# A change to a kernel

A Trainium2 kernel in Tile for eight cores. Each change is traced through the code before it is run; then its result is given, and at the end why.

## The inputs

From the reference program:

~~~python
D_MODEL = 1024
BATCH = 1
SEQ = 1024
DEPTH = 2
N_META = 16
N_MIXERS = 2
RMS_EPS = 1e-6
MLA_HEADS = 8
QK_NOPE = 128
QK_ROPE = 64
V_HEAD = 128
Q_LORA = 384
KV_LORA = 256
MLA_WIDTH = MLA_HEADS * V_HEAD
ROPE_BASE = 10000.0
Q_BLOCK = 128
MASK_VALUE = -1e30
LRU_WIDTH = 1024
LRU_BLOCKS = 4
LRU_BLOCK = LRU_WIDTH // LRU_BLOCKS
CONV_WIDTH = 4
LRU_C = 8.0
kernel_name = 'mla_rglru_interleaved_hybrid'
_drawn_inputs = setup_float32
def setup_float32(seed: int = 0) -> dict:
    key = jax.random.key(0)
    ks = jax.random.split(key, 24)
    n_a = (DEPTH + 1) // 2
    n_b = DEPTH // 2
    d = D_MODEL
    f32 = jnp.float32
    def nrm(k, shape, fan_in):
        return jax.random.normal(k, shape, f32) * (fan_in ** -0.5)
    def gain(k, shape):
        return 1.0 + 0.01 * jax.random.normal(k, shape, f32)
    a_in_cols = Q_LORA + KV_LORA + QK_ROPE + MLA_WIDTH
    u0 = jax.random.uniform(ks[17], (n_b, LRU_WIDTH), f32, minval=0.9, maxval=0.999)
    s0 = u0 ** (1.0 / LRU_C)
    lam = jnp.log(s0) - jnp.log1p(-s0)
    return {
        'x': jax.random.normal(ks[0], (BATCH, SEQ, d), f32),
        'meta_tokens': jax.random.normal(ks[1], (N_META, d), f32),
        'a_norm_g': gain(ks[2], (n_a, d)),
        'a_w_in': nrm(ks[3], (n_a, d, a_in_cols), d),
        'a_q_norm_g': gain(ks[4], (n_a, Q_LORA)),
        'a_kv_norm_g': gain(ks[5], (n_a, KV_LORA)),
        'a_w_uq': nrm(ks[6], (n_a, Q_LORA, MLA_HEADS * (QK_NOPE + QK_ROPE)), Q_LORA),
        'a_w_ukv': nrm(ks[7], (n_a, KV_LORA, MLA_HEADS * (QK_NOPE + V_HEAD)), KV_LORA),
        'a_w_out': nrm(ks[8], (n_a, MLA_WIDTH, d), MLA_WIDTH),
        'b_norm_g': gain(ks[9], (n_b, d)),
        'b_w_in': nrm(ks[10], (n_b, d, 2 * LRU_WIDTH), d),
        'b_conv_w': nrm(ks[11], (n_b, CONV_WIDTH, LRU_WIDTH), CONV_WIDTH),
        'b_conv_b': 0.01 * jax.random.normal(ks[12], (n_b, LRU_WIDTH), f32),
        'b_w_rg': nrm(ks[13], (n_b, LRU_BLOCKS, LRU_BLOCK, LRU_BLOCK), LRU_BLOCK),
        'b_b_rg': 0.01 * jax.random.normal(ks[14], (n_b, LRU_WIDTH), f32),
        'b_w_ig': nrm(ks[15], (n_b, LRU_BLOCKS, LRU_BLOCK, LRU_BLOCK), LRU_BLOCK),
        'b_b_ig': 0.01 * jax.random.normal(ks[16], (n_b, LRU_WIDTH), f32),
        'b_lam': lam,
        'b_w_out': nrm(ks[18], (n_b, LRU_WIDTH, d), LRU_WIDTH),
        'final_norm_g': gain(ks[19], (d,)),
    }
def setup_float32(seed=0):
    import zlib
    import numpy as np
    out = dict(_drawn_inputs(seed))
    spreads = {}
    factors = {'a_norm_g': 8.0,
     'a_q_norm_g': 8.0,
     'a_kv_norm_g': 8.0,
     'b_norm_g': 40.448,
     'b_b_rg': 64.0,
     'b_b_ig': 64.0,
     'final_norm_g': 181.113,
     'b_conv_b': 41.364}
    for name, (base, spread) in spreads.items():
        noise = np.random.default_rng([zlib.crc32(name.encode()), seed]).standard_normal(out[name].shape)
        drawn = base * np.exp(spread * noise) if base else spread * noise
        out[name] = __import__('jax').numpy.asarray(drawn.astype(out[name].dtype))
    for name, factor in factors.items():
        out[name] = (out[name] * factor).astype(out[name].dtype)
    return out
def setup_inputs():
    return {k: jnp.asarray(v).astype(jnp.bfloat16) for k, v in setup_float32(0).items()}
~~~

## The kernel

This version passes the check below. Parts that the changes do not touch are left out, as marked.

~~~python
from contextlib import ExitStack
import numpy as np
from concourse import mybir, bass
from concourse.libnrt import PhysicalAddress, get_dma_mask_from_physical, logical_to_physical_core_id
BF = mybir.dt.bfloat16
F16 = mybir.dt.float16
F32 = mybir.dt.float32
ALU = mybir.AluOpType
AF = mybir.ActivationFunctionType
AX = mybir.AxisListType
G = [list(range(8))]
ALLAX = ("core_a", "core_b", "hbm")
W = 144
EPS = 1e-6
SC = 192.0 ** -0.5
def input_shard_spec():
    return {
        "a_w_uq": (None, None, ALLAX),
        "a_w_ukv": (None, None, ALLAX),
    }
def _rope_rows(pos):
    inv = 10000.0 ** (-np.arange(0, 64, 2, dtype=np.float64) / 64)
    ang = np.outer(inv, pos.astype(np.float64))
    c, s = np.cos(ang), np.sin(ang)
    cos = np.concatenate([c, c], 0)
    sin = np.concatenate([-s, s], 0)
    return cos, sin
# ... lines 28 to 52 left out
def kernel(tc, ins, outs):
# ... lines 54 to 60 left out
    V, S, P, T, D = nc.vector, nc.scalar, nc.gpsimd, nc.tensor, nc.sync
    with tc.sbuf_pool(name="sb", bufs=1) as sb, tc.sbuf_pool(name="wk", bufs=2) as wk, \
            tc.psum_pool(name="ps", bufs=1) as ps:
        def st(shape, dt, name):
            return sb.tile(shape, dt, name=name)
        paS = ExitStack()
        pa = paS.enter_context(tc.sbuf_pool(name="pa", bufs=1))
        def sA(shape, dt, name):
            return pa.tile(shape, dt, name=name)
        def sB(shape, dt, name):
            return pb_.tile(shape, dt, name=name)
        def psS():
            return ps.tile([128, 1024], F32, name="pS", tag="pS", bufs=3)
        def psX():
            return ps.tile([128, 512], F32, name="pX", tag="pX", bufs=1)
        def psT():
            return ps.tile([128, 1024], F16, name="pT", tag="pT", bufs=1)
        rot = [0]
        def psG():
            rot[0] += 1
            return psS() if rot[0] % 4 else psX()
        def behind(load, trig):
            tc.add_manual_dep(load.ins, trig.ins.name, SYNC, reason="bulk load behind the exchange")
        onr = st([128, W], F16, "onr")
        P.memset(onr[:], 1.0)
        wz = st([128, 512], BF, "wz")
        V.memset(wz[:], 0.0)
        def warm(n):
            pw = psX()
            for _ in range(n):
                T.matmul(pw[:], lhsT=wz[:, 0:128], rhs=wz[:], start=True, stop=True)
        warm(18)
        class Act:
            users, cur = [], None
            def __getattr__(self, n):
                return getattr(nc.scalar, n)
            def activation(self, out, in_, func, **k):
                r = nc.scalar.activation(out, in_, func, **k)
                if func in (AF.Ln, AF.Exp, AF.Tanh, AF.Sqrt):
                    tc.add_manual_dep(r.ins, Act.cur.ins.name, NOSYNC, reason="act table")
                    Act.users.append(r)
                return r
            def table(self, name):
                r = nc.scalar.preload_act_table_set(name)
                for u in Act.users:
                    tc.add_manual_dep(r.ins, u.ins.name, NOSYNC, reason="act table")
                Act.users, Act.cur = [], r
        S = Act()
        SYNC = mybir.DependencyInfo(mybir.DependencyClass.Sync, mybir.DependencyReason.DATA)
        NOSYNC = mybir.DependencyInfo(mybir.DependencyClass.NoSync, mybir.DependencyReason.DATA)
        epc = st([128, 8], F32, "epc")
        for i_, v_ in enumerate((1024 * EPS, 384 * EPS, 256 * EPS, float(np.log(32.0)), EPS)):
            V.memset(epc[:, i_:i_ + 1], v_)
        def rsqrt(dst, src, e, b=None):
            S.activation(dst, src, AF.Ln, bias=epc[:, e:e + 1])
            if b is None:
                S.activation(dst, dst, AF.Exp, scale=-0.5)
            else:
                S.activation(dst, dst, AF.Exp, scale=-0.5, bias=epc[:, b:b + 1])
        pid = nc.sync.partition_id()
# ... lines 121 to 125 left out
        S.dma_start(out=xh[32:48, :], in_=ins["meta_tokens"][:, :])
        S.dma_start(out=wina[:, 0:4, 384:704], in_=wina_v[:, 0:4, 384:704])
        x = ins["x"]
        D.dma_start(out=xs[:], in_=x[0, bass.ds(pid * 128, 128), :])
        pc = st([128, 330], F16, "pc")
        D.dma_start(out=xh[0:16, :], in_=x[0, bass.ds((pid * 128 + 1008) % 1024, 16), :])
# ... lines 132 to 137 left out
        rows = {}
        def prow(tile, eng, ti, names):
            off = 0
            for nm, n in names:
                src = ins[nm]
                if nm == "b_conv_w":
                    src = src.rearrange("o j (k p) -> (o j k) p", p=128)
                else:
                    src = src.rearrange("o (k p) -> (o k) p", p=128)
                eng.dma_start(out=tile[off:off + n, :], in_=src)
                rows[nm] = (ti, off, n)
                off += n
        prow(prm, P, 0, [("a_norm_g", 8), ("a_q_norm_g", 3), ("a_kv_norm_g", 2)])
        S.dma_start(out=ca[:], in_=ca_d[:, :])
        S.table("natural_log_exp_and_others")
        D.dma_start(out=pc[:], in_=pc_d[bass.ds(pid, 1), :, :].rearrange("o p c -> p (o c)"))
        prow(prm2, P, 1, [("b_norm_g", 8), ("b_conv_w", 32), ("b_conv_b", 8), ("b_lam", 8)])
        P.memset(brow[:], 0.0)
        P.dma_start(out=brow[0:1, 0:1024], in_=ins["b_b_rg"][:, :])
        P.dma_start(out=brow[0:1, 1024:2048], in_=ins["b_b_ig"][:, :])
        D.dma_start(out=wina[:, 4:8, 384:704], in_=wina_v[:, 4:8, 384:704])
        D.dma_start(out=wina[:, :, 0:384], in_=wina_v[:, :, 0:384])
        wukv = sA([128, 2, 256], BF, "wukv")
        D.dma_start(out=wukv[:], in_=ins["a_w_ukv"].rearrange("o (k p) n -> p (o k) n", p=128))
        wuq = sA([128, 3, 256], BF, "wuq")
        D.dma_start(out=wuq[:, :, 0:192], in_=ins["a_w_uq"].rearrange("o (k p) n -> p (o k) n", p=128))
        qt = sA([128, 1040], F16, "qt")
        D.dma_start(out=qt[:], in_=qt_d[:, :])
        D.dma_start(out=wina[:, :, 704:1088], in_=wina_v[:, :, 704:1088])
        D.dma_start(out=wina[:, :, 1088:1472], in_=wina_v[:, :, 1088:1472])
# ... lines 168 to 170 left out
        wrg = st([128, 8, 256], BF, "wrg")
        wig = st([128, 8, 256], BF, "wig")
        identb = ca[:, 0:128]
# ... lines 174 to 176 left out
        is0 = st([128, 1], F32, "is0")
# ... lines 178 to 182 left out
        prmT2 = st([128, 128], F32, "prmT2")
        def pcol(nm):
            t, o, n = rows[nm]
            return (prmT, prmT2)[t][:, o:o + n]
# ... lines 187 to 192 left out
        for o, e_ in ((128, V), (192, P)):
            e_.tensor_copy(wkr[:, :, o:o + 32], wina[:, :, 672:704])
            e_.tensor_copy(wkr[:, :, o + 32:o + 64], wina[:, :, 640:672])
        junk = st([128, 1024], BF, "junk")
# ... lines 197 to 210 left out
        ga = pcol("a_norm_g")
        def groups(n):
            k = 0
            while k < n:
                yield k, min(3, n - k)
                k += 3
        def gview(pt, n):
            return pt[:, 0:n * W].rearrange("p (k t) -> p k t", t=W)
        for k0, n in groups(8):
# ... lines 220 to 226 left out
        def latent(cols, w, nt):
            pt = psG()
            for i in range(nt):
                for k in range(8):
                    T.matmul(pt[:, i * W:(i + 1) * W], lhsT=w[:, k, cols + i * 128:cols + (i + 1) * 128], rhs=hnT[:, k, :],
                             start=(k == 0), stop=(k == 7))
            return pt
        def latnorm(pt, n, dst, gcol, dim):
            sq = wk.tile([128, 3, W], BF, name="sq")
            S.activation(sq[:, 0:n, :], gview(pt, n), AF.Square)
            pb = psX()
            for i in range(n):
                T.matmul(pb[:, 0:W], lhsT=ones, rhs=sq[:, i, :], start=(i == 0), stop=(i == n - 1))
            rs = wk.tile([128, W], F32, name="rs")
            rsqrt(rs[:], pb[:, 0:W], {384: 1, 256: 2}[dim])
            for i in range(n):
                V.scalar_tensor_tensor(lat[:, dst + i, :], pt[:, i * W:(i + 1) * W], gqs[:, gcol + i:gcol + i + 1], rs[:], ALU.mult, ALU.mult)
# ... lines 244 to 247 left out
        ALLG = dict(replica_groups=G, shared_outs=[gatk[:], gatq[:]], sems=2)
# ... lines 249 to 256 left out
        with tc.collective(**ALLG) as cc:
# ... lines 258 to 260 left out
            nq = cc.remote_dma_broadcast_einops(gatq[:], latq, remote_sem=cc.sems[1], repeat="R p f -> S p R f")
            cc.wait_inc(cc.sems[0], nk, acquire=[gatk[:]])
            cc.wait_inc(cc.sems[1], nq, acquire=[gatq[:]])
        tq = cc.triggers[-1]
        behind(D.dma_start(out=wina[:, :, 1472:1728], in_=wina_v[:, :, 1472:1728]), tq)
        behind(D.dma_start(out=wouta[:], in_=ins["a_w_out"].rearrange("o (k p) n -> p (o k) n", p=128)), tq)
        behind(D.dma_start(out=winb[:, :, 0:1024], in_=winb_v[:, :, 0:1024]), tq)
        behind(D.dma_start(out=wrg[:], in_=ins["b_w_rg"].rearrange("o g (kk p) j -> p (o g kk) j", p=128)), tq)
        behind(D.dma_start(out=wig[:], in_=ins["b_w_ig"].rearrange("o g (kk p) j -> p (o g kk) j", p=128)), tq)
# ... lines 270 to 276 left out
        convd = st([128, 32, 128], BF, "convd")
        cw = pcol("b_conv_w")
        for j in range(4):
            P.tensor_tensor(convd[:, 8 * j:8 * j + 8, :], identb.unsqueeze(1).to_broadcast([128, 8, 128]),
                            cw[:, 8 * j:8 * j + 8].unsqueeze(2).to_broadcast([128, 8, 128]), ALU.mult)
        S.table("exp_and_others")
        gsil = sA([128, 8, W], F16, "gsil")
        def gmm(k0, n, pt=None):
            pt = psG() if pt is None else pt
            for i in range(n):
                for k in range(8):
                    c = 704 + (k0 + i) * 128
                    T.matmul(pt[:, i * W:(i + 1) * W], lhsT=wina[:, k, c:c + 128], rhs=hnT[:, k, :], start=(k == 0), stop=(k == 7))
            return k0, n, pt
        def gsilu(k0, n, pt):
            th = wk.tile([128, 3, W], F32, name="th")
            S.activation(th[:, 0:n, :], gview(pt, n), AF.Tanh, scale=0.5)
            V.tensor_scalar(th[:, 0:n, :], th[:, 0:n, :], 0.5, 0.5, ALU.mult, ALU.add)
            V.tensor_tensor(gsil[:, k0:k0 + n, :], gview(pt, n), th[:, 0:n, :], ALU.mult)
        gsilu(*gmm(0, 3))
        gsilu(*gmm(3, 3))
        gk = gatk[:].rearrange("p r (k t) -> p r k t", t=W)
        gq = gatq[:].rearrange("p r (k t) -> p r k t", t=W)
        qn = sA([128, 1152], F16, "qn")
        qr = sA([128, 1152], F16, "qr")
        kn = sA([128, 1040], F16, "kn")
        kr = sA([128, 1040], F16, "kr")
        P.memset(qn[:, 0:112], 0.0)
        P.memset(qr[:, 0:112], 0.0)
        vv = sA([128, 9, 129], F16, "vv")
        P.memset(vv[:, :, 128:129], 1.0)
        prob = [sA([128, 1152], F16, f"prob{i}") for i in range(4)]
        for p_ in prob:
            P.memset(p_[:, 0:112], 0.0)
        probm = sA([128, 768], F16, "probm")
        P.memset(probm[:], 0.0)
        gm = sA([128, 2, 128], F16, "gm")
        P.memset(gm[:], 0.0)
        orh = sA([128, 8, 128], F16, "orh")
        P.memset(orh[:], 0.0)
        V.tensor_copy(gm[:, :, 112:128], gk[:, 0, 0:2, 0:16])
        V.tensor_copy(kr[:, 0:16], gk[:, 0, 2, 0:16])
        V.tensor_copy(kr[:, 16:1040].rearrange("p (r t) -> p r t", t=128), gk[:, :, 2, 16:W])
        for c in range(2):
            pt = psG()
            for i in range(2):
                T.matmul(pt[:, 0:512], lhsT=wukv[:, i, 0:128], rhs=gk[:, 4 * c:4 * c + 4, i, 16:W], start=(i == 0), stop=(i == 1))
            S.copy(kn[:, 16 + 512 * c:16 + 512 * c + 512], pt[:, 0:512])
        for c in range(3):
            pt = psG()
            bl = range(1 + 4 * c, min(9, 5 + 4 * c)) if c < 2 else [0]
            for n_, b in enumerate(bl):
                for i in range(2):
                    l = gm[:, i, :] if b == 0 else gk[:, b - 1, i, 16:W]
                    T.matmul(pt[:, n_ * 128:(n_ + 1) * 128], lhsT=l, rhs=wukv[:, i, 128:256], start=(i == 0), stop=(i == 1))
            nb = len(bl)
            V.tensor_copy(vv[:, bl[0]:bl[0] + nb, 0:128], pt[:, 0:nb * 128].rearrange("p (b d) -> p b d", d=128))
        pm = psG()
        for i in range(2):
            T.matmul(pm[:, 0:16], lhsT=wukv[:, i, 0:128], rhs=gk[:, 0, i, 0:16], start=(i == 0), stop=(i == 1))
        S.copy(kn[:, 0:16], pm[:, 0:16])
        def qproj(c):
            pt = psG()
            for i in range(3):
                T.matmul(pt[:, 0:512], lhsT=wuq[:, i, 0:128], rhs=gq[:, 4 * c:4 * c + 4, i, 16:W], start=(i == 0), stop=(i == 2))
            S.copy(qn[:, 128 + 512 * c:128 + 512 * c + 512], pt[:, 0:512])
            pt = psG()
            for i in range(3):
                T.matmul(pt[:, 0:512], lhsT=wuq[:, i, 128:256], rhs=gq[:, 4 * c:4 * c + 4, i, 16:W], start=(i == 0), stop=(i == 2))
            V.tensor_tensor(qr[:, 128 + 512 * c:128 + 512 * c + 512], pt[:, 0:512], qt[:, 16 + 512 * c:16 + 512 * c + 512], ALU.mult)
        ob = sA([128, 9, 128], F16, "ob")
        grp = [[8], [7], [6], [5], [4], [3], [0, 1, 2]]
        mxs, exps = {}, {}
        def smm(t):
            sS = psS()
            mx = wk.tile([128, 12], F32, name="mx", bufs=5)
            mxs[t] = mx
            exps[t] = []
            if len(grp[t]) > 1:
                pr, off, poff = probm, 0, 0
            else:
                pr, off, poff = prob[t % 4], 0, 0
            reds = []
            for n_, i in enumerate(grp[t]):
                K = 16 + 128 * i
                ql_ = qn[:, 128 * i:128 * i + 128]
                qr_ = qr[:, 128 * i:128 * i + 128]
                d0 = K - 128 if i else 0
                chunks = []
                o = 16 if K > 1024 else 0
                if o:
                    chunks.append((0, 16, ps.tile([128, 512], F32, name="pTx", tag="pT", bufs=1)[:, 0:16]))
# ... lines 369 to 371 left out
                for (a, b, sv) in chunks:
                    m0, m1 = max(a, d0), min(b, K)
                    hasm = m1 > m0
                    T.matmul(sv, lhsT=ql_, rhs=kn[:, a:b], start=True, stop=False)
                    T.matmul(sv, lhsT=qr_, rhs=kr[:, a:b], start=False, stop=not hasm)
                    if hasm:
                        mk = ca[:, 128 + m0 - d0:128 + m1 - d0] if i else ca[:, 384:400]
                        T.matmul(sv[:, m0 - a:m1 - a], lhsT=identb, rhs=mk, start=False, stop=True)
                reds += [sv for (_, _, sv) in chunks]
                exps[t].append((n_, pr[:, poff + 112 + o:poff + 112 + K], sS[:, off:off + K - o]))
# ... lines 382 to 386 left out
            for ci, sv in enumerate(reds):
                V.tensor_reduce(mx[:, ci:ci + 1], sv, AX.X, ALU.max)
            if len(grp[t]) > 1:
                V.tensor_scalar(mx[:, 4:4 + n], mx[:, 0:n], -SC, None, ALU.mult)
                return
            if n == 3:
                V.tensor_tensor(mx[:, 0:1], mx[:, 0:1], mx[:, 1:2], ALU.max)
            if n == 1:
                V.tensor_scalar(mx[:, 4:5], mx[:, 0:1], -SC, None, ALU.mult)
            else:
                V.tensor_scalar(mx[:, 4:5], mx[:, 0:1], mx[:, n - 1:n], -SC, ALU.max, ALU.mult)
        def sexp(t):
            for n_, dst, src in exps[t]:
                S.activation(dst, src, AF.Exp, bias=mxs[t][:, 4 + n_:5 + n_], scale=SC)
        def transp(t):
            nb = sum(i + 1 for i in grp[t])
            pr = probm if len(grp[t]) > 1 else prob[t % 4]
            pts = wk.tile([128, 1152], F16, name="pts", bufs=3)
            banks = [(0, min(8, nb), psT())]
            if nb > 8:
                banks.append((8, nb, ps.tile([128, 1024], F16, name="pXt", tag="pX", bufs=1)))
# ... lines 408 to 410 left out
            for c0, c1, pT in banks:
                V.tensor_copy(pts[:, c0 * 128:c1 * 128], pT[:, 0:(c1 - c0) * 128])
            return pts
        def pv(t, pts):
            mx = mxs[t]
            n = len(grp[t])
            po = psX()
            c = 0
            for n_, i in enumerate(grp[t]):
                for b in range(i + 1):
                    T.matmul(po[:, n_ * 129:(n_ + 1) * 129], lhsT=pts[:, c * 128:(c + 1) * 128], rhs=vv[:, b, :], start=(b == 0), stop=(b == i))
                    c += 1
            p3 = po[:, 0:n * 129].rearrange("p (n d) -> p n d", d=129)
            V.reciprocal(mx[:, 8:8 + n], p3[:, :, 128])
            if n == 1:
                i = grp[t][0]
                r = S.activation(ob[:, i, :], po[:, 0:128], AF.Copy, scale=mx[:, 8:9])
                Act.users.append(r)
                return r
            return V.tensor_tensor(ob[:, 0:3, :], p3[:, :, 0:128], mx[:, 8:8 + n].unsqueeze(2).to_broadcast([128, n, 128]), ALU.mult)
        def steps():
            prev = None
            for t in range(7):
                pts = transp(t)
                if prev is not None:
                    pv(t - 1, prev)
                if t + 3 < 7:
                    smm(t + 3)
                    sexp(t + 3)
                prev = pts
            return pv(6, prev)
        with tc.manual_schedule(engines={mybir.EngineType.PE, mybir.EngineType.DVE, mybir.EngineType.Activation}):
            qproj(1)
            qproj(0)
            pm = psX()
            for i in range(3):
                T.matmul(pm[:, 16:32], lhsT=wuq[:, i, 0:128], rhs=gq[:, 0, i, 0:16], start=(i == 0), stop=(i == 2))
# ... lines 448 to 456 left out
            sexp(2)
            last = steps()
            gsilu(*gmm(6, 2))
        orx = sA([128, 8, 128], F16, "orx")
        with tc.collective(replica_groups=G, shared_outs=[orx[:], orh[96:128]], sems=1) as cc:
            n1 = cc.remote_dma_broadcast_einops(orx[:], ob[:, 1:9, :], remote_sem=cc.sems[0], rearrange="R p S f -> S p R f")
            n2 = cc.remote_dma_broadcast_einops(orh[96:128], ob[96:128, 0:8, :], remote_sem=cc.sems[0], rearrange="R p S f -> S p R f")
            cc.wait_inc(cc.sems[0], n1 + n2, acquire=[orx[:], orh[96:128]])
        behind(D.dma_start(out=winb[:, :, 1024:2048], in_=winb_v[:, :, 1024:2048]), cc.triggers[-1])
        S.table("natural_log_exp_and_others")
        yT = sA([128, 8, W], F16, "yT")
        for k0, n in groups(8):
            pt = psG()
            for i in range(n):
                k = k0 + i
                T.matmul(pt[:, i * W + 16:(i + 1) * W], lhsT=orx[:, k, :], rhs=id16[:], start=True, stop=True)
                T.matmul(pt[:, i * W:i * W + 16], lhsT=orh[:, k, :], rhs=id16[:, 112:128], start=True, stop=True)
            V.tensor_tensor(yT[:, k0:k0 + n, :], gview(pt, n), gsil[:, k0:k0 + n, :], ALU.mult)
        hg = st([128, 8, W], BF, "hg")
        h1b = st([128, 8, 128], BF, "h1b")
        sq1 = sA([128, 8, W], BF, "sq1")
        for k0, n in groups(8):
            pt = psG()
            for i in range(n):
                k = k0 + i
                o = slice(i * W, (i + 1) * W)
                for r in range(8):
                    T.matmul(pt[:, o], lhsT=wouta[:, r, k * 128:(k + 1) * 128], rhs=yT[:, r, :], start=(r == 0), stop=False)
                T.matmul(pt[:, i * W + 16:(i + 1) * W], lhsT=xs[:, k * 128:(k + 1) * 128], rhs=identb, start=False, stop=False)
                T.matmul(pt[:, i * W:i * W + 16], lhsT=xh[:, k * 128:(k + 1) * 128], rhs=pc[:, 288:304], start=False, stop=True)
            pv = gview(pt, n)
            V.tensor_tensor(hg[:, k0:k0 + n, :], pv, gb32[:, k0:k0 + n].unsqueeze(2).to_broadcast([128, n, W]), ALU.mult)
            S.activation(sq1[:, k0:k0 + n, :], pv, AF.Square)
            S.copy(h1b[:, k0:k0 + n, :], pv[:, :, 16:W])
        lam = pcol("b_lam")
        l1 = st([128, 8], F32, "l1")
        l2 = st([128, 8], F32, "l2")
        l3 = st([128, 8], F32, "l3")
        l4 = st([128, 8], F32, "l4")
        sp2 = st([128, 8], F32, "sp2")
        sp0 = V.scalar_tensor_tensor(l1[:], lam, -1.0, lam, ALU.mult, ALU.min)
        tc.add_manual_dep(sp0.ins, last.ins.name, NOSYNC, reason="after the attention")
        S.activation(l1[:], l1[:], AF.Exp)
        V.tensor_scalar(l2[:], l1[:], 1.0, None, ALU.add)
        S.activation(l3[:], l2[:], AF.Ln)
        V.tensor_scalar(l4[:], l2[:], 1.0, None, ALU.is_equal)
        V.tensor_tensor(l3[:], l3[:], l4[:], ALU.add)
        V.scalar_tensor_tensor(l2[:], l2[:], 1.0, l4[:], ALU.subtract, ALU.add)
        V.reciprocal(l2[:], l2[:])
        V.tensor_tensor(l3[:], l3[:], l2[:], ALU.mult)
        V.tensor_tensor(l3[:], l3[:], l1[:], ALU.mult)
        V.tensor_scalar(l4[:], lam, -1.0, 0.0, ALU.mult, ALU.max)
        V.tensor_tensor(l3[:], l3[:], l4[:], ALU.add)
        V.tensor_scalar(sp2[:], l3[:], 4.0, None, ALU.mult)
        pb = psX()
        for k in range(8):
            T.matmul(pb[:, 0:W], lhsT=ones, rhs=sq1[:, k, :], start=(k == 0), stop=(k == 7))
        rs1 = st([128, W], F32, "rs1")
        rsqrt(rs1[:], pb[:, 0:W], 0)
        S.table("exp_and_others")
        paS.close()
        paS = ExitStack()
        pb_ = paS.enter_context(tc.sbuf_pool(name="pb", bufs=1, reuse_waits="tile"))
        woutb = sB([128, 8, 1024], BF, "woutb")
        gfin = sB([128, 1024], BF, "gfin")
        D.dma_start(out=woutb[:], in_=ins["b_w_out"].rearrange("o (k p) n -> p (o k) n", p=128))
        D.dma_start(out=gfin[:], in_=ins["final_norm_g"][:].partition_broadcast(128))
        up = sB([128, 8, 3 + W], F16, "up")
        P.memset(up[:, :, 0:3], 0.0)
        zer = sB([128, 128], F32, "zer")
        P.memset(zer[:], 0.0)
        gs2 = sB([128, 8, 128], BF, "gs2")
        og = sB([128, 8, 1024], BF, "og")
        P.memset(og[:], 0.0)
        def rsb(n):
            return rs1[:].unsqueeze(1).to_broadcast([128, n, W])
        def ugroup(k0, n):
            pt = psG()
            for i in range(n):
                for k in range(8):
                    c = (k0 + i) * 128
                    T.matmul(pt[:, i * W:(i + 1) * W], lhsT=winb[:, k, c:c + 128], rhs=hg[:, k, :], start=(k == 0), stop=(k == 7))
            V.tensor_tensor(up[:, k0:k0 + n, 3:3 + W], gview(pt, n), rsb(n), ALU.mult)
        def ggroup(h):
            pt = psG()
            for i in range(4):
                for k in range(8):
                    c = 1024 + (4 * h + i) * 128
                    T.matmul(pt[:, i * 128:(i + 1) * 128], lhsT=winb[:, k, c:c + 128], rhs=hg[:, k, 16:W], start=(k == 0), stop=(k == 7))
            gz = wk.tile([128, 4, 128], F32, name="gz")
            V.scalar_tensor_tensor(gz[:], pt[:, 0:512].rearrange("p (k t) -> p k t", t=128), 0.5,
                                   rs1[:, 16:W].unsqueeze(1).to_broadcast([128, 4, 128]), ALU.mult, ALU.mult)
            th = wk.tile([128, 4, 128], F32, name="thg")
            S.activation(th[:], gz[:], AF.Tanh)
            V.scalar_tensor_tensor(gs2[:, 4 * h:4 * h + 4, :], th[:], 1.0, gz[:], ALU.add, ALU.mult)
        for k0, n in groups(8):
            ugroup(k0, n)
        ggroup(0)
        uc = sB([128, 8, W], F16, "uc")
        cb = pcol("b_conv_b")
        for k0, n in groups(8):
            pt = psG()
            for i in range(n):
                k = k0 + i
                for j in range(4):
                    T.matmul(pt[:, i * W:(i + 1) * W], lhsT=convd[:, 8 * j + k, :], rhs=up[:, k, j:j + W], start=(j == 0), stop=(j == 3))
            V.tensor_tensor(uc[:, k0:k0 + n, :], gview(pt, n), cb[:, k0:k0 + n].unsqueeze(2).to_broadcast([128, n, W]), ALU.add)
        zz = sB([128, 8, W], F32, "zz")
        aa = sB([128, 8, W], F32, "aa")
        thi = sB([128, 8, W], F16, "thi")
        tt = sB([128, 8, W], F32, "tt")
        bb = sB([128, 8, W], F32, "bb")
        sr = sB([128, 8], F32, "sr")
        def gates(w, off, k0, n):
            pt = psG()
            for i in range(n):
                m = k0 + i
                g_ = m // 2
                for kk in range(2):
                    T.matmul(pt[:, i * W:(i + 1) * W], lhsT=w[:, 2 * g_ + kk, (m % 2) * 128:(m % 2) * 128 + 128], rhs=uc[:, 2 * g_ + kk, :],
                             start=(kk == 0), stop=False)
                T.matmul(pt[:, i * W:(i + 1) * W], lhsT=brow[:, off + m * 128:off + (m + 1) * 128], rhs=onr[:], start=False, stop=True)
            return pt
        for k0, n in groups(8):
            pt = gates(wrg, 0, k0, n)
            thr = wk.tile([128, 3, W], F32, name="thr")
            S.activation(thr[:, 0:n, :], gview(pt, n), AF.Tanh, scale=0.5)
            V.scalar_tensor_tensor(zz[:, k0:k0 + n, :], thr[:, 0:n, :], 1.0, sp2[:, k0:k0 + n].unsqueeze(2).to_broadcast([128, n, W]), ALU.add, ALU.mult)
            S.activation(tt[:, k0:k0 + n, :], zz[:, k0:k0 + n, :], AF.Tanh, scale=0.5)
            S.activation(aa[:, k0:k0 + n, :], zz[:, k0:k0 + n, :], AF.Exp, scale=-1.0)
        ggroup(1)
        for k0, n in groups(8):
            pt = gates(wig, 1024, k0, n)
            S.activation(thi[:, k0:k0 + n, :], gview(pt, n), AF.Tanh, scale=0.5)
            V.scalar_tensor_tensor(bb[:, k0:k0 + n, :], thi[:, k0:k0 + n, :], 1.0, uc[:, k0:k0 + n, :], ALU.add, ALU.mult)
        V.tensor_reduce(sr[:], zz[:, :, 16:W], AX.X, ALU.add)
        stat = sB([128, 16], F32, "stat")
        S.activation(stat[:, 0:8], sr[:], AF.Exp, scale=-1.0)
        S.table("sqrt_and_others")
        hh = sB([128, 8, W], F32, "hh")
        cu = sB([128, 8, 128], F32, "cu")
        for k0, n in groups(8):
            kk = slice(k0, k0 + n)
            sq_ = wk.tile([128, 3, W], F32, name="sqt")
            S.activation(sq_[:, 0:n, :], tt[:, kk, :], AF.Sqrt, scale=0.25)
            V.scalar_tensor_tensor(sq_[:, 0:n, :], aa[:, kk, :], 1.0, sq_[:, 0:n, :], ALU.add, ALU.mult)
            P.memset(sq_[:, 0:n, 0:1], 0.5)
            P.tensor_scalar(sq_[:, 0:n, 0:16], sq_[:, 0:n, 0:16], is0[:, 0:1], None, ALU.mult)
            V.tensor_tensor(bb[:, kk, :], bb[:, kk, :], sq_[:, 0:n, :], ALU.mult)
            for m in range(k0, k0 + n):
                V.tensor_tensor_scan(hh[:, m, :], aa[:, m, :], bb[:, m, :], 0.0, ALU.mult, ALU.add)
        V.tensor_copy(stat[:, 8:16], hh[:, :, W - 1:W].rearrange("p m o -> p (m o)"))
        gst = sB([128, 8, 16], F32, "gst")
        with tc.collective(replica_groups=G, shared_outs=[gst[:]], sems=1) as cc:
            n = cc.remote_dma_broadcast_einops(gst[:], stat[:], remote_sem=cc.sems[0], repeat="R p f -> S p R f")
            cc.wait_inc(cc.sems[0], n, acquire=[gst[:]])
        for m in range(8):
            V.tensor_tensor_scan(cu[:, m, :], aa[:, m, 16:W], zer[:], 1.0, ALU.mult, ALU.add)
        gA = gst[:, :, 0:8].rearrange("p r m -> p m r")
        gH = gst[:, :, 8:16].rearrange("p r m -> p m r")
        a2 = sB([128, 8, 8], F32, "a2")
        h2 = sB([128, 8, 8], F32, "h2")
        v64 = lambda o: pc[:, o:o + 8].unsqueeze(1).to_broadcast([128, 8, 8])
        V.tensor_tensor(a2[:], gA, v64(304), ALU.mult)
        V.tensor_tensor(a2[:], a2[:], v64(312), ALU.add)
        V.tensor_tensor(h2[:], gH, v64(320), ALU.mult)
        cs = sB([128, 8, 8], F32, "cs")
        V.tensor_tensor_scan(cs[:].rearrange("p m r -> p (m r)"), a2[:].rearrange("p m r -> p (m r)"),
                             h2[:].rearrange("p m r -> p (m r)"), 0.0, ALU.mult, ALU.add)
        y2 = sB([128, 8, 128], BF, "y2")
        po = psS()
        for k in range(8):
            T.matmul(po[:, k * 128:(k + 1) * 128], lhsT=h1b[:, k, :], rhs=identb, start=(k % 4 == 0), stop=False, skip_group_check=True)
        for m in range(8):
            V.scalar_tensor_tensor(cu[:, m, :], cu[:, m, :], cs[:, m, 7:8], hh[:, m, 16:W], ALU.mult, ALU.add)
            V.tensor_tensor(y2[:, m, :], cu[:, m, :], gs2[:, m, :], ALU.mult)
            for c in range(2):
                T.matmul(po[:, c * 512:(c + 1) * 512], lhsT=y2[:, m, :], rhs=woutb[:, m, c * 512:(c + 1) * 512], start=False, stop=(m == 7), skip_group_check=True)
        ss2 = sB([128, 2], F32, "ss2")
        pg = sB([128, 1024], F32, "pg")
        S.activation(junk[:], po[:], AF.Square, accum_out=ss2[:, 0:1])
        V.tensor_tensor(pg[:], po[:], gfin[:], ALU.mult)
        S.activation(ss2[:, 1:2], ss2[:, 0:1], AF.Sqrt, scale=1.0 / 1024, bias=epc[:, 4:5])
        V.reciprocal(ss2[:, 1:2], ss2[:, 1:2])
        ow = sB([128, 1024], BF, "ow")
        V.tensor_scalar(ow[:], pg[:], ss2[:, 1:2], None, ALU.mult)
        outr = out[0].rearrange("(r p) f -> p r f", p=128)
        with tc.collective(replica_groups=G, shared_outs=[og[:]], sems=2) as cc:
            for arm in tc.SwitchCoreId([mybir.EngineType.Pool], n=256):
                lg = arm.logical
                rk = lg % 8
                ph = logical_to_physical_core_id(lg - lg % 8, arm.node_id_4, trn_type="TRN2")
                dst = PhysicalAddress.from_phys(ph)
                mask = get_dma_mask_from_physical(arm.pa.phys, ph)
                cc.remote_dma(og[:, rk, :], ow[:], remote_sem=cc.sems[rk // 4], pid=dst.pnc, routing_id=arm.pa.rid, dma_engine_mask=mask)
                if rk == 0:
                    for h in range(2):
                        total = 0
                        for q in range(4 * h, 4 * h + 4):
                            pq_ = logical_to_physical_core_id(lg - lg % 8 + q, arm.node_id_4, trn_type="TRN2")
                            total += bin(get_dma_mask_from_physical(pq_, ph)).count("1")
                        cc.wait_inc(cc.sems[h], total, acquire=[og[:, 4 * h:4 * h + 4, :]])
        D.dma_start(out=outr[:, 0:4], in_=og[:, 0:4])
        S.dma_start(out=outr[:, 4:8], in_=og[:, 4:8])
        paS.close()
~~~

## The check

Each version is built for the chip and then run in the instruction-level simulator with its race detector on. The run must end, and the outputs must be finite and agree with the reference within bounds. A version can fail by a data race, a semaphore race, a deadlock, NaN or inf, wrong values, a read of memory that it has not written, or a refusal by the build. The simulator fills memory that was never written with NaN and refuses most reads of bytes that still belong to an earlier tile. Tile gives a tile its slot at its first write; tiles of one tag take their slots in the order in which the code first writes them, while other ready work may be reordered; a deadlock over slots is found when the kernel is built.

## Change 1, to the kernel above

~~~diff
--- before.py
+++ after.py
@@ -471,7 +471,7 @@
                 k = k0 + i
                 T.matmul(pt[:, i * W + 16:(i + 1) * W], lhsT=orx[:, k, :], rhs=id16[:], start=True, stop=True)
                 T.matmul(pt[:, i * W:i * W + 16], lhsT=orh[:, k, :], rhs=id16[:, 112:128], start=True, stop=True)
-            V.tensor_tensor(yT[:, k0:k0 + n, :], gview(pt, n), gsil[:, k0:k0 + n, :], ALU.mult)
+            ylast = V.tensor_tensor(yT[:, k0:k0 + n, :], gview(pt, n), gsil[:, k0:k0 + n, :], ALU.mult)
         hg = st([128, 8, W], BF, "hg")
         h1b = st([128, 8, 128], BF, "h1b")
         sq1 = sA([128, 8, W], BF, "sq1")
@@ -495,7 +495,7 @@
         l4 = st([128, 8], F32, "l4")
         sp2 = st([128, 8], F32, "sp2")
         sp0 = V.scalar_tensor_tensor(l1[:], lam, -1.0, lam, ALU.mult, ALU.min)
-        tc.add_manual_dep(sp0.ins, last.ins.name, NOSYNC, reason="after the attention")
+        tc.add_manual_dep(sp0.ins, ylast.ins.name, NOSYNC, reason="after the attention")
         S.activation(l1[:], l1[:], AF.Exp)
         V.tensor_scalar(l2[:], l1[:], 1.0, None, ALU.add)
         S.activation(l3[:], l2[:], AF.Ln)
@@ -526,7 +526,7 @@
         zer = sB([128, 128], F32, "zer")
         P.memset(zer[:], 0.0)
         gs2 = sB([128, 8, 128], BF, "gs2")
-        og = sB([128, 8, 1024], BF, "og")
+        og = sB([128, 2, 8, 512], BF, "og")
         P.memset(og[:], 0.0)
         def rsb(n):
             return rs1[:].unsqueeze(1).to_broadcast([128, n, W])
@@ -537,36 +537,38 @@
                     c = (k0 + i) * 128
                     T.matmul(pt[:, i * W:(i + 1) * W], lhsT=winb[:, k, c:c + 128], rhs=hg[:, k, :], start=(k == 0), stop=(k == 7))
             V.tensor_tensor(up[:, k0:k0 + n, 3:3 + W], gview(pt, n), rsb(n), ALU.mult)
+        ENG = {mybir.EngineType.PE, mybir.EngineType.DVE, mybir.EngineType.Activation}
+        gz = sB([128, 8, 128], F32, "gz")
+        thg = sB([128, 8, 128], F32, "thg")
+        uc = sB([128, 8, W], F16, "uc")
+        cb = pcol("b_conv_b")
+        zz = sB([128, 8, W], F32, "zz")
+        aa = sB([128, 8, W], F32, "aa")
+        thi = sB([128, 8, W], F32, "thi")
+        tt = sB([128, 8, W], F32, "tt")
+        vw = sB([128, 8, W], F32, "vw")
+        hh = sB([128, 8, W], F32, "hh")
+        cu = sB([128, 8, 128], F32, "cu")
+        stat = sB([128, 16], F32, "stat")
+        gst = sB([128, 8, 16], F32, "gst")
+        y2 = sB([128, 8, 128], BF, "y2")
+        pg = sB([128, 1024], F32, "pg")
+        ow = sB([128, 1024], BF, "ow")
+        ss2 = sB([128, 4], F32, "ss2")
         def ggroup(h):
             pt = psG()
             for i in range(4):
                 for k in range(8):
                     c = 1024 + (4 * h + i) * 128
                     T.matmul(pt[:, i * 128:(i + 1) * 128], lhsT=winb[:, k, c:c + 128], rhs=hg[:, k, 16:W], start=(k == 0), stop=(k == 7))
-            gz = wk.tile([128, 4, 128], F32, name="gz")
-            V.scalar_tensor_tensor(gz[:], pt[:, 0:512].rearrange("p (k t) -> p k t", t=128), 0.5,
+            return pt
+        def gzev(h, pt):
+            V.scalar_tensor_tensor(gz[:, 4 * h:4 * h + 4, :], pt[:, 0:512].rearrange("p (k t) -> p k t", t=128), 0.5,
                                    rs1[:, 16:W].unsqueeze(1).to_broadcast([128, 4, 128]), ALU.mult, ALU.mult)
-            th = wk.tile([128, 4, 128], F32, name="thg")
-            S.activation(th[:], gz[:], AF.Tanh)
-            V.scalar_tensor_tensor(gs2[:, 4 * h:4 * h + 4, :], th[:], 1.0, gz[:], ALU.add, ALU.mult)
-        for k0, n in groups(8):
-            ugroup(k0, n)
-        ggroup(0)
-        uc = sB([128, 8, W], F16, "uc")
-        cb = pcol("b_conv_b")
-        for k0, n in groups(8):
-            pt = psG()
-            for i in range(n):
-                k = k0 + i
-                for j in range(4):
-                    T.matmul(pt[:, i * W:(i + 1) * W], lhsT=convd[:, 8 * j + k, :], rhs=up[:, k, j:j + W], start=(j == 0), stop=(j == 3))
-            V.tensor_tensor(uc[:, k0:k0 + n, :], gview(pt, n), cb[:, k0:k0 + n].unsqueeze(2).to_broadcast([128, n, W]), ALU.add)
-        zz = sB([128, 8, W], F32, "zz")
-        aa = sB([128, 8, W], F32, "aa")
-        thi = sB([128, 8, W], F16, "thi")
-        tt = sB([128, 8, W], F32, "tt")
-        bb = sB([128, 8, W], F32, "bb")
-        sr = sB([128, 8], F32, "sr")
+        def gtanh(h):
+            h4 = slice(4 * h, 4 * h + 4)
+            S.activation(thg[:, h4, :], gz[:, h4, :], AF.Tanh)
+            P.scalar_tensor_tensor(gs2[:, h4, :], thg[:, h4, :], 1.0, gz[:, h4, :], ALU.add, ALU.mult)
         def gates(w, off, k0, n):
             pt = psG()
             for i in range(n):
@@ -577,85 +579,125 @@
                              start=(kk == 0), stop=False)
                 T.matmul(pt[:, i * W:(i + 1) * W], lhsT=brow[:, off + m * 128:off + (m + 1) * 128], rhs=onr[:], start=False, stop=True)
             return pt
-        for k0, n in groups(8):
-            pt = gates(wrg, 0, k0, n)
-            thr = wk.tile([128, 3, W], F32, name="thr")
-            S.activation(thr[:, 0:n, :], gview(pt, n), AF.Tanh, scale=0.5)
-            V.scalar_tensor_tensor(zz[:, k0:k0 + n, :], thr[:, 0:n, :], 1.0, sp2[:, k0:k0 + n].unsqueeze(2).to_broadcast([128, n, W]), ALU.add, ALU.mult)
-            S.activation(tt[:, k0:k0 + n, :], zz[:, k0:k0 + n, :], AF.Tanh, scale=0.5)
-            S.activation(aa[:, k0:k0 + n, :], zz[:, k0:k0 + n, :], AF.Exp, scale=-1.0)
-        ggroup(1)
-        for k0, n in groups(8):
-            pt = gates(wig, 1024, k0, n)
-            S.activation(thi[:, k0:k0 + n, :], gview(pt, n), AF.Tanh, scale=0.5)
-            V.scalar_tensor_tensor(bb[:, k0:k0 + n, :], thi[:, k0:k0 + n, :], 1.0, uc[:, k0:k0 + n, :], ALU.add, ALU.mult)
-        V.tensor_reduce(sr[:], zz[:, :, 16:W], AX.X, ALU.add)
-        stat = sB([128, 16], F32, "stat")
-        S.activation(stat[:, 0:8], sr[:], AF.Exp, scale=-1.0)
-        S.table("sqrt_and_others")
-        hh = sB([128, 8, W], F32, "hh")
-        cu = sB([128, 8, 128], F32, "cu")
-        for k0, n in groups(8):
-            kk = slice(k0, k0 + n)
-            sq_ = wk.tile([128, 3, W], F32, name="sqt")
-            S.activation(sq_[:, 0:n, :], tt[:, kk, :], AF.Sqrt, scale=0.25)
-            V.scalar_tensor_tensor(sq_[:, 0:n, :], aa[:, kk, :], 1.0, sq_[:, 0:n, :], ALU.add, ALU.mult)
-            P.memset(sq_[:, 0:n, 0:1], 0.5)
-            P.tensor_scalar(sq_[:, 0:n, 0:16], sq_[:, 0:n, 0:16], is0[:, 0:1], None, ALU.mult)
-            V.tensor_tensor(bb[:, kk, :], bb[:, kk, :], sq_[:, 0:n, :], ALU.mult)
-            for m in range(k0, k0 + n):
-                V.tensor_tensor_scan(hh[:, m, :], aa[:, m, :], bb[:, m, :], 0.0, ALU.mult, ALU.add)
-        V.tensor_copy(stat[:, 8:16], hh[:, :, W - 1:W].rearrange("p m o -> p (m o)"))
-        gst = sB([128, 8, 16], F32, "gst")
+        pw = [None]
+        def dummy(n, after=None):
+            for _ in range(n):
+                d = T.matmul(pw[0][:, 0:512], lhsT=wz[:, 0:128], rhs=wz[:], start=True, stop=True)
+                if after is not None:
+                    tc.add_manual_dep(d.ins, after.ins.name, SYNC, reason="keeps the PE clock up")
+        with tc.manual_schedule(engines=ENG):
+            for k0, n in groups(8):
+                ugroup(k0, n)
+            p0 = ggroup(0)
+            gzev(0, p0)
+            gtanh(0)
+            for k0, n in groups(8):
+                pt = psG()
+                for i in range(n):
+                    k = k0 + i
+                    for j in range(4):
+                        T.matmul(pt[:, i * W:(i + 1) * W], lhsT=convd[:, 8 * j + k, :], rhs=up[:, k, j:j + W], start=(j == 0), stop=(j == 3))
+                V.tensor_tensor(uc[:, k0:k0 + n, :], gview(pt, n), cb[:, k0:k0 + n].unsqueeze(2).to_broadcast([128, n, W]), ALU.add)
+            for k0, n in groups(8):
+                pt = gates(wrg, 0, k0, n)
+                thr = wk.tile([128, 3, W], F32, name="thr", bufs=3)
+                S.activation(thr[:, 0:n, :], gview(pt, n), AF.Tanh, scale=0.5)
+                V.scalar_tensor_tensor(zz[:, k0:k0 + n, :], thr[:, 0:n, :], 1.0, sp2[:, k0:k0 + n].unsqueeze(2).to_broadcast([128, n, W]), ALU.add, ALU.mult)
+            for k0, n in groups(8):
+                kk = slice(k0, k0 + n)
+                S.activation(aa[:, kk, :], zz[:, kk, :], AF.Exp, scale=-1.0)
+                S.activation(tt[:, kk, :], zz[:, kk, :], AF.Tanh, scale=0.5)
+                V.memset(aa[:, kk, 0:1], 0.0)
+                V.memset(tt[:, kk, 0:1], 1.0)
+                V.scalar_tensor_tensor(vw[:, kk, :], aa[:, kk, :], 1.0, uc[:, kk, :], ALU.add, ALU.mult)
+                V.tensor_scalar(vw[:, kk, 0:16], vw[:, kk, 0:16], is0[:, 0:1], None, ALU.mult)
+                if k0 == 0:
+                    p1 = ggroup(1)
+                    gzev(1, p1)
+            gtanh(1)
+            for m in range(8):
+                V.tensor_tensor_scan(cu[:, m, :], aa[:, m, 16:W], zer[:], 1.0, ALU.mult, ALU.add)
+            V.tensor_copy(stat[:, 0:8], cu[:, :, 127:128].rearrange("p m o -> p (m o)"))
+            for k0, n in groups(8):
+                pt = gates(wig, 1024, k0, n)
+                kk = slice(k0, k0 + n)
+                S.activation(thi[:, kk, :], gview(pt, n), AF.Tanh, scale=0.5)
+                P.scalar_tensor_tensor(vw[:, kk, :], thi[:, kk, :], 1.0, vw[:, kk, :], ALU.add, ALU.mult)
+            S.table("sqrt_and_others")
+            for k0, n in groups(8):
+                kk = slice(k0, k0 + n)
+                S.activation(tt[:, kk, :], tt[:, kk, :], AF.Sqrt, scale=0.25)
+            pw[0] = psX()
+            dummy(8)
+            po = [psS(), psS()]
+            for c in range(2):
+                for k in range(4):
+                    T.matmul(po[c][:, k * 128:(k + 1) * 128], lhsT=h1b[:, 4 * c + k, :], rhs=identb, start=(k == 0), stop=False, skip_group_check=True)
+            for k0, n in groups(8):
+                kk = slice(k0, k0 + n)
+                V.tensor_tensor(vw[:, kk, :], vw[:, kk, :], tt[:, kk, :], ALU.mult)
+                for m in range(k0, k0 + n):
+                    sc_ = V.tensor_tensor_scan(hh[:, m, :], aa[:, m, :], vw[:, m, :], 0.0, ALU.mult, ALU.add)
+                    dummy(2, sc_)
+            sc_ = V.tensor_copy(stat[:, 8:16], hh[:, :, W - 1:W].rearrange("p m o -> p (m o)"))
+            dummy(4, sc_)
         with tc.collective(replica_groups=G, shared_outs=[gst[:]], sems=1) as cc:
             n = cc.remote_dma_broadcast_einops(gst[:], stat[:], remote_sem=cc.sems[0], repeat="R p f -> S p R f")
             cc.wait_inc(cc.sems[0], n, acquire=[gst[:]])
-        for m in range(8):
-            V.tensor_tensor_scan(cu[:, m, :], aa[:, m, 16:W], zer[:], 1.0, ALU.mult, ALU.add)
         gA = gst[:, :, 0:8].rearrange("p r m -> p m r")
         gH = gst[:, :, 8:16].rearrange("p r m -> p m r")
         a2 = sB([128, 8, 8], F32, "a2")
         h2 = sB([128, 8, 8], F32, "h2")
         v64 = lambda o: pc[:, o:o + 8].unsqueeze(1).to_broadcast([128, 8, 8])
-        V.tensor_tensor(a2[:], gA, v64(304), ALU.mult)
-        V.tensor_tensor(a2[:], a2[:], v64(312), ALU.add)
-        V.tensor_tensor(h2[:], gH, v64(320), ALU.mult)
         cs = sB([128, 8, 8], F32, "cs")
-        V.tensor_tensor_scan(cs[:].rearrange("p m r -> p (m r)"), a2[:].rearrange("p m r -> p (m r)"),
-                             h2[:].rearrange("p m r -> p (m r)"), 0.0, ALU.mult, ALU.add)
-        y2 = sB([128, 8, 128], BF, "y2")
-        po = psS()
-        for k in range(8):
-            T.matmul(po[:, k * 128:(k + 1) * 128], lhsT=h1b[:, k, :], rhs=identb, start=(k % 4 == 0), stop=False, skip_group_check=True)
-        for m in range(8):
-            V.scalar_tensor_tensor(cu[:, m, :], cu[:, m, :], cs[:, m, 7:8], hh[:, m, 16:W], ALU.mult, ALU.add)
-            V.tensor_tensor(y2[:, m, :], cu[:, m, :], gs2[:, m, :], ALU.mult)
+        rst = sB([128, 2], F32, "rst")
+        with tc.manual_schedule(engines=ENG):
+            d_ = V.tensor_tensor(a2[:], gA, v64(304), ALU.mult)
+            dummy(2, d_)
+            V.tensor_tensor(h2[:], gH, v64(320), ALU.mult)
+            V.tensor_tensor(a2[:], a2[:], v64(312), ALU.add)
+            V.tensor_tensor_scan(cs[:].rearrange("p m r -> p (m r)"), a2[:].rearrange("p m r -> p (m r)"),
+                                 h2[:].rearrange("p m r -> p (m r)"), 0.0, ALU.mult, ALU.add)
+            def stt(m):
+                V.scalar_tensor_tensor(cu[:, m, :], cu[:, m, :], cs[:, m, 7:8], hh[:, m, 16:W], ALU.mult, ALU.add)
+            stt(0)
+            for m in range(8):
+                if m < 7:
+                    stt(m + 1)
+                V.tensor_tensor(y2[:, m, :], cu[:, m, :], gs2[:, m, :], ALU.mult)
+                for c in range(2):
+                    T.matmul(po[c][:, 0:512], lhsT=y2[:, m, :], rhs=woutb[:, m, c * 512:(c + 1) * 512], start=False, stop=(m == 7), skip_group_check=True)
+            S.activation(junk[:, 0:512], po[0][:, 0:512], AF.Square, accum_out=ss2[:, 0:1])
+            V.tensor_tensor(pg[:, 512:1024], po[1][:, 0:512], gfin[:, 512:1024], ALU.mult)
+            V.tensor_scalar(ss2[:, 2:3], ss2[:, 0:1], 1.0 / 1024, EPS, ALU.mult, ALU.add)
+            S.activation(junk[:, 512:1024], po[1][:, 0:512], AF.Square, accum_out=ss2[:, 1:2])
+            V.tensor_tensor(pg[:, 0:512], po[0][:, 0:512], gfin[:, 0:512], ALU.mult)
+            S.activation(rst[:, 0:1], ss2[:, 1:2], AF.Sqrt, scale=1.0 / 1024, bias=ss2[:, 2:3])
+            V.reciprocal(rst[:, 1:2], rst[:, 0:1])
             for c in range(2):
-                T.matmul(po[:, c * 512:(c + 1) * 512], lhsT=y2[:, m, :], rhs=woutb[:, m, c * 512:(c + 1) * 512], start=False, stop=(m == 7), skip_group_check=True)
-        ss2 = sB([128, 2], F32, "ss2")
-        pg = sB([128, 1024], F32, "pg")
-        S.activation(junk[:], po[:], AF.Square, accum_out=ss2[:, 0:1])
-        V.tensor_tensor(pg[:], po[:], gfin[:], ALU.mult)
-        S.activation(ss2[:, 1:2], ss2[:, 0:1], AF.Sqrt, scale=1.0 / 1024, bias=epc[:, 4:5])
-        V.reciprocal(ss2[:, 1:2], ss2[:, 1:2])
-        ow = sB([128, 1024], BF, "ow")
-        V.tensor_scalar(ow[:], pg[:], ss2[:, 1:2], None, ALU.mult)
+                V.tensor_scalar(ow[:, c * 512:(c + 1) * 512], pg[:, c * 512:(c + 1) * 512], rst[:, 1:2], None, ALU.mult)
         outr = out[0].rearrange("(r p) f -> p r f", p=128)
-        with tc.collective(replica_groups=G, shared_outs=[og[:]], sems=2) as cc:
+        with tc.collective(replica_groups=G, shared_outs=[og[:]], sems=4) as cc:
             for arm in tc.SwitchCoreId([mybir.EngineType.Pool], n=256):
                 lg = arm.logical
                 rk = lg % 8
-                ph = logical_to_physical_core_id(lg - lg % 8, arm.node_id_4, trn_type="TRN2")
-                dst = PhysicalAddress.from_phys(ph)
-                mask = get_dma_mask_from_physical(arm.pa.phys, ph)
-                cc.remote_dma(og[:, rk, :], ow[:], remote_sem=cc.sems[rk // 4], pid=dst.pnc, routing_id=arm.pa.rid, dma_engine_mask=mask)
-                if rk == 0:
-                    for h in range(2):
-                        total = 0
-                        for q in range(4 * h, 4 * h + 4):
-                            pq_ = logical_to_physical_core_id(lg - lg % 8 + q, arm.node_id_4, trn_type="TRN2")
-                            total += bin(get_dma_mask_from_physical(pq_, ph)).count("1")
-                        cc.wait_inc(cc.sems[h], total, acquire=[og[:, 4 * h:4 * h + 4, :]])
-        D.dma_start(out=outr[:, 0:4], in_=og[:, 0:4])
-        S.dma_start(out=outr[:, 4:8], in_=og[:, 4:8])
+                phys = [logical_to_physical_core_id(lg - rk + q, arm.node_id_4, trn_type="TRN2") for q in range(8)]
+                dst = PhysicalAddress.from_phys(phys[0])
+                if rk:
+                    for c in range(2):
+                        cs_ = slice(c * 512, (c + 1) * 512)
+                        cc.remote_dma(og[:, c, rk, :], ow[:, cs_], remote_sem=cc.sems[2 * c + rk // 4], pid=dst.pnc, routing_id=arm.pa.rid,
+                                      dma_engine_mask=get_dma_mask_from_physical(arm.pa.phys, phys[0]))
+                else:
+                    for c in range(2):
+                        for h in range(2):
+                            lo = max(1, 4 * h)
+                            total = sum(bin(get_dma_mask_from_physical(phys[q], phys[0])).count("1") for q in range(lo, 4 * h + 4))
+                            cc.wait_inc(cc.sems[2 * c + h], total, acquire=[og[:, c, lo:4 * h + 4, :]])
+        D.dma_start(out=outr[:, 0, :], in_=ow[:])
+        e_ = [S, D]
+        for c in range(2):
+            for h in range(2):
+                lo = max(1, 4 * h)
+                e_[h].dma_start(out=outr[:, lo:4 * h + 4, c * 512:(c + 1) * 512], in_=og[:, c, lo:4 * h + 4, :])
         paS.close()
~~~

### Trace

1. The hunks in order.
- `ylast` names the last `yT` product, and `sp0` gets a NOSYNC edge to it instead of `last`.
- `og` becomes `[128, 2, 8, 512]`.
- `gz`, `thg`, `uc` to `ss2` are declared early in pool `pb`. `bb` becomes `vw`, `thi` becomes F32, and the wk tags `gz`, `thg` and `sqt` go. `thr` gets bufs=3.
- `ggroup` splits into matmuls, `gzev` and `gtanh`, with a Pool `scalar_tensor_tensor` at its end.
- The recurrence moves into `manual_schedule` over PE, DVE and ACT. `dummy` matmuls go into a `pX` tile.
- `po` becomes two `pS` tiles, and the final norm goes by halves.
- The output gather uses four semaphores, and rank 0 stores its own `ow`.

2. First edge. `sp0` and `ylast` are both VectorE, and `ylast` is traced before `sp0`. The edge points backward; `l1` does not feed `yT`. No cycle.

3. Space. Added to `pb`: `gz` 4096, `thg` 4096, `thi` 2304, and about 16 bytes for `ss2` and `rst`; `sr` drops 32. Removed from `wk`: `gz` 2×2048, `thg` 2×2048, `sqt` 2×1728; `thr` adds 1728. The net is about 0.6 KiB of growth per partition, and `og` stays 16384 bytes. The full total is not formable from the printed lines.

4. Is the start of the recurrence still right? The old factor at column 0 was 0.5, times `is0`. Now `V.memset(aa[:, kk, 0:1], 0.0)` gives `(0+1)*uc`, and `V.memset(tt[:, kk, 0:1], 1.0)` gives sqrt(0.25) = 0.5. The product is 0.5·(1+thi)·uc, and columns 0 to 15 are multiplied by `is0` as before. Zeroing `aa` at column 0 only multiplies the scan's initial 0.0. `cu` reads `aa[:, m, 16:W]`, so it never meets that zero.

5. Are both memsets placed between the right accesses? `aa` and `tt` are written by ACT first and the memsets overwrite one column; the readers `vw`, the scans and the Sqrt come later. These are ordinary tile accesses, so Tile adds the waits across engines. For k0 = 0, 3, 6 the slices hold 3, 3, 2 blocks, which covers all eight.

6. `stat[:, 0:8]` was exp(−Σ zz) over columns 16 to 143. It now copies `cu[:, :, 127:128]`, the product of exp(−zz) over the same 128 columns, with `zer` added and initial 1.0. These are the same quantity. `cu` is overwritten by `stt(m)` only after the exchange, and `stat` was copied before it.

7. Pool operands. `P.scalar_tensor_tensor(gs2...)` and `P.scalar_tensor_tensor(vw...)` read `thg`, `gz`, `thi`, `vw`, all SBUF. The Trainium skill states that GpSimd cannot touch PSUM, and no operand here lies there. Whether the builder accepts this opcode on Pool is not stated by the skill; the kernel already runs `tensor_tensor` and `tensor_scalar` there. The in-place `vw` names the same elements for input and output. A residual doubt remains.

8. Can the fixed order deadlock over PSUM slots? `psG` takes `pX` on each fourth call and one of three `pS` slots otherwise. Trip k0=0 of `gates(wrg)` is evacuated by the Tanh before the next trip's tile appears; `ggroup(1)` by `gzev(1)` right after; `gates(wig)` trips by their Tanh. Every reader of these `psG` tiles stands before the next allocation in the code, so every slot wait points backward. `thr`, with three buffers for three trips, never waits on its own loop's trips.

9. The `dummy` tile. `pw[0] = psX()` is first written by `dummy(8)`, after all `psG` calls. No later tile takes `pX`, so holding it through the exchange starves nothing. Each `dummy(2, sc_)` makes PE wait on a scan already placed on DVE; that scan needs `vw` (Pool), `tt` (ACT) and `aa`, whose PE inputs precede. After the exchange `d_` needs only `gst` and `pc`. Repeated PE writes to one bank come from one in-order engine with no row tiles, so no bank conflict follows. `wz` was set to zero at the start.

10. `po[c]`: for c=0 and 1, k=0 starts and k=1..3 do not, all in the first 2 KiB bank of each tile. The skill has a starting matmul clear the bank's bits, so columns 128 to 511 are overwritten by k=1..3, then `y2` matmuls m=0..7 accumulate over 512 columns. Each bank sees one start, and `h1b` index 4c+k covers 0 to 7.

11. Final norm. ACT squares `po[0]` while DVE reads `po[1]`: different banks. Then ACT's square of `po[1]` conflicts with DVE's `pg[:, 512:1024]` read, and DVE's `pg[:, 0:512]` with the first square; both pairs share a bank across engines and Tile serializes them. `ss2[:, 2:3]` is s0/1024 + EPS, passed as bias, so the Sqrt takes (s0+s1)/1024 + EPS. `ss2` columns 0, 1, 2 are all written first. Each `tensor_tensor` has one PSUM input.

12. ACT tables. `S.table("sqrt_and_others")` follows all Tanh and Exp users in ACT's order, and Sqrt follows it. No Exp remains afterwards.

13. Gather counts. For c=0, h=0 rank 0 waits on sem 0 for the mask bits of q=1,2,3; senders rk=1..3 use `sems[2*c + rk // 4]` = 0. For c=0, h=1, q=4..7 against sem 1. For c=1 sems 2 and 3 likewise. Each wait needs every increment its semaphore receives. Does rank 0's missing send leave a short count? `lo = max(1, 4 * h)` excludes q=0, so no.

14. Reads of `og`. Acquired slices `og[:, c, lo:4h+4, :]` match the four stores exactly; row 0 is stored from `ow`, all 1024 columns of which both halves wrote. On the other cores `og` holds zeros from `P.memset(og[:], 0.0)`, so its stores read written memory. `og[:, c, rk, :]` is `[128, 512]`, as is `ow[:, cs_]`. Stores to `outr` are disjoint: row 0, then rows 1 to 3 and 4 to 7 by column halves. An arm with a wait and no send is new; earlier arms already differed, with waits only in rank 0.

15. Names. `last` is left unused; `cs_` does not shadow `cs`; `e_`, `phys` and `rst` are set before use; `gst` is filled by the exchange before `gA` reads it.

16. No certain fault emerges. The riskiest new access is the read of `og` without rank 0's own send, closed by `lo = max(1, 4 * h)` in both the waits and the stores. Remaining doubts are the Pool `scalar_tensor_tensor` at build time and the uneven arms. A pass is forecast.

Verdict before the run: it passes the check (chance of passing: 77 in 100).

### Result

The version was refused by the build.

~~~text
ValueError: I-1042: Engine Pool is invalid for TensorScalarPtr instruction. Must be DVE. A scalar_tensor_tensor runs only on the Vector engine (DVE), and the compiler refuses the program. Use nc.vector.scalar_tensor_tensor
~~~

## Trying a fix

I-1042 says that a scalar_tensor_tensor was issued on Pool and runs only on DVE. Two printed lines do this, both set by the change: `P.scalar_tensor_tensor(gs2[:, h4, :], ...)` in `gtanh`, and `P.scalar_tensor_tensor(vw[:, kk, :], ...)` in the wig loop. The message names neither; the first stands earlier in the trace, and the second would be refused after it. Step 7 left the opcode as a doubt and weighed only the operands' memory. In the kernel before, both products of this shape, into `gs2` and `bb`, were VectorE instructions. A repair has to supply the same (in0 + 1)·in1 on an accepted engine. Moving both to `V` needs no further instruction or tile and puts them in the fixed VectorE order of `manual_schedule`, whose set holds DVE and not Pool.

~~~diff
--- before.py
+++ after.py
@@ -569,5 +569,5 @@
             h4 = slice(4 * h, 4 * h + 4)
             S.activation(thg[:, h4, :], gz[:, h4, :], AF.Tanh)
-            P.scalar_tensor_tensor(gs2[:, h4, :], thg[:, h4, :], 1.0, gz[:, h4, :], ALU.add, ALU.mult)
+            V.scalar_tensor_tensor(gs2[:, h4, :], thg[:, h4, :], 1.0, gz[:, h4, :], ALU.add, ALU.mult)
         def gates(w, off, k0, n):
             pt = psG()
@@ -623,5 +623,5 @@
                 kk = slice(k0, k0 + n)
                 S.activation(thi[:, kk, :], gview(pt, n), AF.Tanh, scale=0.5)
-                P.scalar_tensor_tensor(vw[:, kk, :], thi[:, kk, :], 1.0, vw[:, kk, :], ALU.add, ALU.mult)
+                V.scalar_tensor_tensor(vw[:, kk, :], thi[:, kk, :], 1.0, vw[:, kk, :], ALU.add, ALU.mult)
             S.table("sqrt_and_others")
             for k0, n in groups(8):
~~~

Both instructions now name the engine that the message requires, with the same operands and arithmetic. Each waits for a Tanh placed earlier in ACT's order, whose matmuls precede it on PE, so the fixed orders form no cycle. No bytes or semaphore counts change. What remains is what the refusal may have hidden: the full SBUF total, the uneven arms of the output gather, and the rewritten schedule. These outweigh the risk of the patch itself. Chance of passing: 77 in 100.

The patched version was refused by the build.

~~~text
ValueError: After the barrier signal I-1327 (kernel.py:680), a core can reach the end of the program without waiting for the barrier (by arm 4 of any switch_core_id). On that path, issue one of the tc.collective's transfers or signals, or call its wait_entry_barrier.
~~~

### A second try, on top of the first

The first fault is gone, and one that it hid now shows: after barrier signal I-1327 (kernel.py:680) a core can end, through arm 4, without waiting for the barrier. The line is likely the output gather's, the last collective and the only printed one with `SwitchCoreId`. Under `if rk:`, an arm with `rk` 0 has no transfer, and its `cc.wait_inc` calls only declare counts. A repair has to supply a transfer, a signal or the explicit wait. The draft with `cc.wait_entry_barrier()` lacked the keyword `synchronizes`, whose meaning is not printed, so a transfer is chosen. Rank 0 sends one half, c=0, to itself on `sems[0]`. That total must then count q=0, and its acquire takes row 0. Row 0 is still stored from `ow`.

~~~diff
--- before.py
+++ after.py
@@ -684,13 +684,12 @@
                 phys = [logical_to_physical_core_id(lg - rk + q, arm.node_id_4, trn_type="TRN2") for q in range(8)]
                 dst = PhysicalAddress.from_phys(phys[0])
-                if rk:
-                    for c in range(2):
-                        cs_ = slice(c * 512, (c + 1) * 512)
-                        cc.remote_dma(og[:, c, rk, :], ow[:, cs_], remote_sem=cc.sems[2 * c + rk // 4], pid=dst.pnc, routing_id=arm.pa.rid,
-                                      dma_engine_mask=get_dma_mask_from_physical(arm.pa.phys, phys[0]))
-                else:
+                for c in range(2 if rk else 1):
+                    cs_ = slice(c * 512, (c + 1) * 512)
+                    cc.remote_dma(og[:, c, rk, :], ow[:, cs_], remote_sem=cc.sems[2 * c + rk // 4], pid=dst.pnc, routing_id=arm.pa.rid,
+                                  dma_engine_mask=get_dma_mask_from_physical(arm.pa.phys, phys[0]))
+                if rk == 0:
                     for c in range(2):
                         for h in range(2):
-                            lo = max(1, 4 * h)
+                            lo = max(1 - (c == 0), 4 * h)
                             total = sum(bin(get_dma_mask_from_physical(phys[q], phys[0])).count("1") for q in range(lo, 4 * h + 4))
                             cc.wait_inc(cc.sems[2 * c + h], total, acquire=[og[:, c, lo:4 * h + 4, :]])
~~~

Every arm now issues a transfer, as each did in the passing kernel, so no path skips the barrier. For c=0, h=0 the bound `lo` is 0 and the count covers q=0 to 3, matching four senders; for c=1, h=0 it stays 1, matching three. The stores keep their own `lo`. A miscount would show as a race or a hang, but the sums agree. The simulator has not yet judged the rewritten recurrence, its schedule or its values. Chance of passing: 80 in 100.

The patched version passed the check.

The run confirms both cures for the check: each product is on an engine that the build accepts, and every arm issues a transfer. It does not test the hunks alone, and the patched version was not run on a chip. Given up are the change's Pool placement of both products, which VectorE now runs, and half of rank 0's dropped self-send: the c=0 half travels unread. Try 1 says step 7 "weighed only the operands' memory"; it also weighed the in-place `vw` and Pool's existing opcodes.

## Why change 1 failed

Two rules decide the case, and both come from the build's messages. The first is that a `scalar_tensor_tensor` runs only on VectorE. Each of the two `P` lines breaks it by itself. In the printed lines of the kernel before the change, every `scalar_tensor_tensor` went through `V`, while Pool computed only with memsets, copies, `tensor_tensor` and one `tensor_scalar`.

The second is that every core which passes a collective's barrier signal must also wait for that barrier, by whichever arm of a `SwitchCoreId` it goes, through a transfer, a signal or the explicit wait. Before the change `cc.remote_dma` stood outside any condition, so every arm had a transfer. The four `cc.wait_inc` calls in rank 0's new arm could not stand in for it: such a call declares a count and by default executes nothing. The second patch's hunk starts at line 684, at `phys = `, which puts line 680 at the output gather's `with tc.collective`. The message's "arm 4" need not mean rank 4: only arms with `rk` 0 lacked a transfer, and giving them one removed the refusal. The first refusal hid this fault.

On a chip. The build refuses this version, so no program exists and nothing reaches a chip.

The trace in hindsight. Step 7 stopped short. It quoted both Pool products, settled that their operands lie in SBUF, and left the opcode as a residual doubt beside "the kernel already runs `tensor_tensor` and `tensor_scalar` there". That remark is true, but it does not show that a fused opcode with a tensor, a scalar and a second tensor is as legal on Pool as those two. The printed kernel hinted otherwise.

Step 14 saw the second fault's place: "An arm with a wait and no send is new". It then set this aside because "earlier arms already differed, with waits only in rank 0". Those arms differed in declared counts, yet each had a send. The question left out was what makes rank 0 wait for the barrier once its send is gone.

Step 16 named both doubts, and both were refusals, yet it ranked the `og` read as the riskiest access and forecast a pass. Step 13's totals hold for the change as written; the patched version adds q=0 to the first of them because rank 0 sends that half again.

Step 3's sum holds: 4096 + 4096 + 2304 + 16 − 32 − 4096 − 4096 − 3456 + 1728 is 560 bytes, about 0.55 KiB, but it mixes two pools. Steps 8 and 12 hold.

To carry over. When a change moves an instruction from VectorE to Pool, check that the opcode itself is accepted there, not only that its operands avoid PSUM. When it takes the only send out of one arm of a collective, check what else makes that core wait for the barrier; a `cc.wait_inc` with its defaults does not.
